# A change to a kernel

A Trainium2 kernel in raw Bass. Each change is traced through the code before it is run; then its result is given, and at the end why.

## The inputs

From the reference program:

~~~python
D_MODEL = 1024
BATCH = 1
SEQ = 256
DEPTH = 1
DEC_BATCH = 1
DEC_SEQ = 1024
PAST_LEN = 256
GRID_W = 64
EPS = 1e-6
D_HY = 512
HY_SHORT = 3
N_BANDS = 8
FILT_EMB = 1 + 2 * N_BANDS
FILT_HID = 64
DECAY_SLOW = -math.log(1e-2) / 1.5
DECAY_FAST = -math.log(1e-2) / 0.3
D_FN = 512
N_FN_GROUPS = 4
FN_GROUP = D_FN // N_FN_GROUPS
D_RG = 1024
N_RG_BLOCKS = 8
RG_BLOCK = D_RG // N_RG_BLOCKS
RG_CONV = 4
RG_C = 8.0
D_FF = -(-8 * D_MODEL // (3 * 256)) * 256
D_IN = 3 * D_HY + D_FN + 2 * D_RG + 3 * D_MODEL
SPLITS = (3 * D_HY, 3 * D_HY + D_FN, 3 * D_HY + D_FN + D_RG, 3 * D_HY + D_FN + 2 * D_RG)
kernel_name = 'hybrid_hyena_fnet_rglru_prefix_step'
_drawn_inputs = setup_inputs
def setup_inputs(seed: int = 0) -> dict:
    key = jax.random.key(seed)
    ks = iter(jax.random.split(key, 48))
    def nrm(shape, scale):
        return jax.random.normal(next(ks), shape, jnp.float32) * scale
    D = D_MODEL
    lam_u = jax.random.uniform(next(ks), (DEPTH, 2, D_RG), jnp.float32, 0.9, 0.999)
    return {
        'x_prompt': nrm((BATCH, SEQ, D), 1.0),
        'x_sample': nrm((DEC_BATCH, DEC_SEQ, D), 1.0),
        'c': nrm((DEC_BATCH, D), 1.0),
        'state_rglru': nrm((DEC_BATCH, DEPTH, 2, D_RG), 0.5),
        'c_ctx': nrm((D,), 1.0),
        'norm1_g': 1.0 + nrm((DEPTH, D), 0.02),
        'norm2_g': 1.0 + nrm((DEPTH, D), 0.02),
        'w_ada': nrm((DEPTH, D, 6 * D), 0.5 * D ** -0.5),
        'b_ada': nrm((DEPTH, 6 * D), 0.01),
        'w_in': nrm((DEPTH, D, D_IN), D ** -0.5),
        'hy_conv_w': nrm((DEPTH, HY_SHORT, 3 * D_HY), HY_SHORT ** -0.5),
        'hy_conv_b': nrm((DEPTH, 3 * D_HY), 0.01),
        'hy_f_w1': nrm((DEPTH, FILT_EMB, FILT_HID), FILT_EMB ** -0.5),
        'hy_f_b1': nrm((DEPTH, FILT_HID), 0.1),
        'hy_f_w2': nrm((DEPTH, FILT_HID, FILT_HID), FILT_HID ** -0.5),
        'hy_f_b2': nrm((DEPTH, FILT_HID), 0.1),
        'hy_f_w3': nrm((DEPTH, FILT_HID, 4 * D_HY), FILT_HID ** -0.5),
        'hy_f_freq': 1.0 + nrm((DEPTH, FILT_HID), 0.1),
        'hy_bias': nrm((DEPTH, 2, D_HY), 0.1),
        'w_a': nrm((DEPTH, D_HY, D), D_HY ** -0.5),
        'w_b': nrm((DEPTH, D_FN, D), D_FN ** -0.5),
        'rg_conv_w': nrm((DEPTH, RG_CONV, D_RG), RG_CONV ** -0.5),
        'rg_conv_b': nrm((DEPTH, D_RG), 0.01),
        'rg_wr': nrm((DEPTH, 2, N_RG_BLOCKS, RG_BLOCK, RG_BLOCK), RG_BLOCK ** -0.5),
        'rg_br': nrm((DEPTH, 2, D_RG), 0.01),
        'rg_wi': nrm((DEPTH, 2, N_RG_BLOCKS, RG_BLOCK, RG_BLOCK), RG_BLOCK ** -0.5),
        'rg_bi': nrm((DEPTH, 2, D_RG), 0.01),
        'rg_lam': jnp.log(lam_u) - jnp.log1p(-lam_u),
        'w_c': nrm((DEPTH, D_RG, D), D_RG ** -0.5),
        'w_o': nrm((DEPTH, D, D), D ** -0.5),
        'w_gu': nrm((DEPTH, D, 2 * D_FF), D ** -0.5),
        'w_down': nrm((DEPTH, D_FF, D), D_FF ** -0.5),
        'final_g': 1.0 + nrm((D,), 0.02),
    }
def setup_inputs(seed=0):
    import zlib
    import numpy as np
    out = dict(_drawn_inputs(seed))
    spreads = {}
    factors = {'state_rglru': 8.0,
     'norm1_g': 3.687,
     'norm2_g': 8.0,
     'rg_br': 29.325,
     'rg_bi': 26.166,
     'final_g': 7.554,
     'rg_conv_b': 6.258}
    for name, (base, spread) in spreads.items():
        noise = np.random.default_rng([zlib.crc32(name.encode()), seed]).standard_normal(out[name].shape)
        drawn = base * np.exp(spread * noise) if base else spread * noise
        out[name] = __import__('jax').numpy.asarray(drawn.astype(out[name].dtype))
    for name, factor in factors.items():
        out[name] = (out[name] * factor).astype(out[name].dtype)
    return out
~~~

## The kernel

This version passes the check below. Parts that the changes do not touch are left out, as marked.

~~~python
import math
from contextlib import ExitStack
import numpy as np
import concourse.bass as bass
from concourse import mybir
F32 = mybir.dt.float32
F32R = mybir.dt.float32r
ALU = mybir.AluOpType
ACT = mybir.ActivationFunctionType
AX_X = mybir.AxisListType.X
P = 128
D = 1024
KD = D // P
LAT, CTX = 1024, 256
T = LAT + CTX
NL, NC = LAT // P, CTX // P
NT = NL + NC
PIECES = [(0, 512, 0), (512, 1024, 0), (1024, 1280, 1)]
# ... lines 19 to 22 left out
FF = D_FF // P
# ... lines 24 to 40 left out
V_N1, V_N2, V_FG, V_BADA = 0, KD, 2 * KD, 3 * KD
V_HY = V_BADA + 48
# ... lines 43 to 45 left out
V_ALL = V_SEL + 2
R_MATS = 512
R_CONV, R_CONVB, R_BR, R_BI, R_ST = 0, 4, 5, 7, 9
# ... lines 49 to 60 left out
HALF = 512
# ... lines 62 to 64 left out
DOWN_FIRST, DOWN_STEP = 2, 4
DOWN_GROUPS = [list(range(0, DOWN_FIRST))] + [list(range(d, d + DOWN_STEP)) for d in range(DOWN_FIRST, FF, DOWN_STEP)]
# ... lines 67 to 170 left out
        self.eng, self.sem, self.n = eng, sem, 0
# ... lines 172 to 231 left out
def inverse_places(buf):
    def at(name, a=None, b=None):
        part = 0 if "re" in name else 1
        if a is not None:
            lo, hi = 2 * (a - 1) + part, 2 * (b - 1) + part
            return buf[:, lo:hi + 1:2, :] if a < b else buf[:, lo:hi - 1:-2, :]
# ... lines 238 to 241 left out
    return at
HAS_IMAG = [1 <= q <= 7 or q == 10 for q in range(FH)]
IMAG_AT = {q: (19 if q == 10 else 11 + q) for q in range(FH) if HAS_IMAG[q]}
# ... lines 245 to 250 stand in the diff
    with ctx:
        def sem(name):
            return ctx.enter_context(nc.semaphore(name))
        def sb(stack, name, shape, dt=F32):
            return stack.enter_context(nc.sbuf_tensor(name, shape, dt))
        w_raw = [sb(ctx, f"w_raw{s}", [P, D]) for s in range(2)]
        w_hi = [sb(ctx, f"w_hi{s}", [P, D], F32R) for s in range(2)]
        w_lo = [sb(ctx, f"w_lo{s}", [P, D], F32R) for s in range(2)]
# ... lines 259 to 266 left out
        vec = sb(ctx, "vec", [P, V_ALL])
# ... lines 268 to 281 left out
        banks = ctx.enter_context(nc.psum_tensor("ps", [P, 8 * 512], F32))
        ps = [banks[:, 512 * b:512 * b + 512] for b in range(8)]
# ... lines 284 to 329 left out
        xr_lo.append(sb(st, "xr_lo1", [P, CTX], F32R))
# ... lines 331 to 362 left out
        x1 = sb(low_stack, "x1", [P, KD, T])
        st = ExitStack()
        wo_first = [sb(st, "wo_first0", [P, D], F32R)]
# ... lines 366 to 369 left out
        early = ExitStack()
        sb(early, "under_zraw3", [P, 512])
        zraw3 = sb(early, "zraw3", [P, T])
        early.close()
        early = ExitStack()
        wo_first.append(sb(early, "wo_first1", [P, D], F32R))
        early.close()
        st.close()
        st = ExitStack()
        sb(st, "under_sq_end", [P, D])
# ... lines 380 to 382 left out
        sb(st, "under_sq_first", [P, 136 + D])
        sq_first = sb(st, "sq_first", [P, HALF])
        sq_ctx = sb(st, "sq_ctx", [P, CTX])
# ... lines 386 to 388 left out
        def norm2_u(p, k):
            return x1[:, KD - 1, (k % 2) * CTX:(k % 2 + 1) * CTX] if p else u_st[:, k, :]
        def sq_slot(p, i):
            if p < 2:
                return sq_o[:, :]
            return sq_o[:, (i % 2) * CTX:(i % 2 + 1) * CTX]
# ... lines 395 to 397 left out
        sb(st, "under_u_hi", [P, D])
        u_hi, u_lo = sb(st, "u_hi", [P, D], F32R), sb(st, "u_lo", [P, D], F32R)
        s34_hi, s34_lo = sb(st, "s34_hi", [P, D], F32R), sb(st, "s34_lo", [P, D], F32R)
        s_raw = sb(st, "s_raw", [P, 2, HALF])
        p1_s = sb(st, "p1_s", [P, HALF])
        sb(st, "under_u2_s", [P, 136 + D])
# ... lines 404 to 407 left out
        sb(st, "under_act_raw1", [P, 4 * D])
# ... lines 409 to 414 left out
        wf_hi = list(w_hi) + [sb(st, f"wf_hi{s}", [P, D], F32R) for s in range(2, 6)]
        wf_lo = list(w_lo) + [sb(st, f"wf_lo{s}", [P, D], F32R) for s in range(2, 6)]
        last = ExitStack()
        wo_last = [sb(last, f"wo_last{s}", [P, D], F32R) for s in range(2)]
# ... lines 419 to 426 left out
        act_v = x1[:, KD - 1, :]
# ... lines 428 to 430 left out
        B11 = [(h_hi[:, i, 0:HALF], h_lo[:, i, 0:HALF]) for i in range(KH)]
        B21 = [(h_hi[:, KH + i, 0:HALF], h_lo[:, KH + i, 0:HALF]) for i in range(KH)]
        T1 = [(h_hi[:, i, HALF:LAT], h_lo[:, i, HALF:LAT]) for i in range(KH)]
        T2 = [(h_hi[:, KH + i, HALF:LAT], h_lo[:, KH + i, HALF:LAT]) for i in range(KH)]
# ... lines 435 to 440 stand in the diff
            early_sems.append(early_stack.enter_context(nc.semaphore(name)))
            return early_sems[-1]
        vec_in, consts_in, cvec_in = sem("vec_in"), early("consts_in"), early("cvec_in")
        ident_in = sem("ident_in")
        filt1_in, filt_in = early("filt1_in"), early("filt_in")
        x_loaded = [sem(f"x_loaded{k}") for k in range(KD)]
        ada_in = [early(f"ada_in{s}") for s in range(ADA_FIRST)]
        raw_in = [sem(f"raw_in{s}") for s in range(2)]
        decay_in, w3_in = early("decay_in"), early("w3_in")
        rpack_in = [early(f"rpack_in{s}") for s in range(2)]
        fn_const_in, fn_in, hy_const_in = early("fn_const_in"), early("fn_in"), early("hy_const_in")
# ... lines 452 to 459 stand in the diff
        proj_done = [sem(f"proj_done{b}") for b in range(3)]
        proj_free = [sem(f"proj_free{b}") for b in range(3)]
        mix_done = [sem(f"mix_done{b}") for b in range(MIX_BANKS)]
        mix_free = [sem(f"mix_free{b}") for b in range(MIX_BANKS)]
# ... lines 464 to 468 left out
        csilu_set = early("csilu_set")
        arg_ready = early("arg_ready")
        sin_ready = early("sin_ready")
        ada_row_ready = early("ada_row_ready")
        mod_ready = early("mod_ready")
        sp_ready = early("sp_ready")
        sp_act = early("sp_act")
        sq_ready = sem("sq_ready")
        x_sq_summed = early("x_sq_summed")
        rms_ready, diag_ready, norm_ready = early("rms_ready"), early("diag_ready"), early("norm_ready")
        f_bias_set = early("f_bias_set")
        u_ready, hi_ready, h_ready = early("u_ready"), early("hi_ready"), early("h_ready")
        u_act = early("u_act")
        rin_zero = early("rin_zero")
        hy_base, hy_conved = early("hy_base"), sem("hy_conved")
        taps_ready, taps_sq = early("taps_ready"), early("taps_sq")
        ss_ready = early("ss_ready")
        fa_ready = early("fa_ready")
        k_ready = early("k_ready")
        xr_ready, xr_used = early("xr_ready"), early("xr_used")
        xr_rounded, xr_split, r_split = early("xr_rounded"), early("xr_split"), early("r_split")
        a2_ready = early("a2_ready")
        m2_ready, root_ready = early("m2_ready"), early("root_ready")
        zc_ready, scan_steps = sem("zc_ready"), early("scan_steps")
        fna_ready = early("fna_ready")
        hya_ready = early("hya_ready")
# ... lines 495 to 525 left out
        ahi_ready, act_ready = sem("ahi_ready"), sem("act_ready")
        down_split = sem("down_split")
        f_done = [sem(f"f_done{b}") for b in range(8)]
        f_free = [sem(f"f_free{b}") for b in range(8)]
# ... lines 530 to 536 stand in the diff
        TURN_UNIT = 5 + ROWS_FIRST
        u_setup = MixUnits([0] * MIX_BANKS, 6 + ROWS_FIRST)
        u_taps = MixUnits(u_setup.after(1), 5)
        u1 = MixUnits(u_taps.after(1), 1 + 1 + 3 + 5 + 3 + 1)
# ... lines 541 to 547 left out
        LAST_GROUP = len(DOWN_GROUPS) - 1
# ... lines 549 to 551 left out
        END_RSTD = (ps[4][:, 0:512], ps[5][:, 0:512], ps[6][:, 0:256])
# ... lines 553 to 602 left out
        def _(sp):
            def load_tile(t, slot):
                sp.dma_start(w_raw[slot][:], stream[t]).then_inc(raw_in[slot], 16)
# ... lines 606 to 612 left out
            sp.dma_start(vec[:], dr["vec"]).then_inc(vec_in, 16)
# ... lines 614 to 626 left out
            for stored in (k_stored, za_stored, zb_stored, zc_stored, gate_stored, hy_stored[0], hy_stored[1]):
                sp.sem_inc(stored, 16)
            sp.sem_inc(zc_stored, 16)
# ... lines 630 to 638 left out
            def l1_pass(i, last):
# ... lines 640 to 644 left out
                sp.dma_start(dr["hy_s"][2 * i + 1], hout[1][:]).then_inc(hy_stored[1], 16)
                if not last:
# ... lines 647 to 651 left out
                    sp.dma_start(dr["hy_s"][2 * i + 2], hout[0][:]).then_inc(hy_stored[0], 16)
                sp.wait_ge(k_ready, i + 1)
                sp.dma_start(dr["k_s"][i], kstage[:]).then_inc(k_stored, 16)
# ... lines 655 to 658 left out
            sp.dma_start(dr["hy_s"][0], hout[0][:]).then_inc(hy_stored[0], 16)
# ... lines 660 to 662 left out
            def l2_chunk(n):
# ... lines 664 to 680 left out
                if n:
                    sp.wait_ge(zc_stored, 16 * n + 16)
                    sp.dma_start(dr["zc_s"][n - 1], g_ry[1 - s][:]).then_inc(zc_stored, 16)
            for s in range(2):
                sp.wait_ge(hy_stored[s], 16 * (1 + TILES_L1 // 2))
# ... lines 686 to 688 left out
            sp.wait_ge(k_stored, 16 * 9)
# ... lines 690 to 693 left out
            def load_z(n, src):
                buf, loaded, _, splits = raw_z(n)
# ... lines 696 to 713 left out
            def l3_pass(c, first, last):
                t = 6 * c + L3_TILE0
                for order in range(2):
                    load_ahead(t + 3 * order, 3 * order % 2)
                    store_gate(c, 3 * order)
                    if first and order == 0:
                        sp.wait_ge(zc_ready, KD + 1)
                        sp.wait_ge(zc_stored, 16 * KD + 16)
                        sp.dma_start(dr["zc_s"][KD - 1], g_ry[1][:]).then_inc(zc_stored, 16)
                        sp.dma_start(dr["state_out"], fin[:]).then_inc(y_stored, 16)
                        sp.wait_ge(zc_stored, 16 * (2 + KD))
# ... lines 725 to 780 left out
            for m in range(KD):
                sp.wait_ge(m_split, m + 1)
                sp.dma_start(x1[:, m, :], dr["x"][m]).then_inc(x_loaded[m], 16)
                load_ahead(OUT_TILE0 + 16 + m, m % 2)
            def load_unit(j, first=False):
# ... lines 786 to 790 left out
                sp.dma_start(w_raw[0][:], stream[2 * j + (MIX_TILES + 2)]).then_inc(raw_in[0], 16)
                sp.wait_ge(u_split, j + 1)
                sp.dma_start(w_raw[1][:], stream[2 * j + (MIX_TILES + 3)]).then_inc(raw_in[1], 16)
# ... lines 794 to 809 left out
            for d, h in enumerate((h_hi, h_lo)):
                raw = h[:, 0:3, 0:HALF].bitcast(F32)
                for k, (a, e, _) in enumerate(PIECES):
                    sp.dma_start(raw[:, k, 0:e - a], dr["act_s"][d][:, a:e]).then_inc(row_loaded[d], 16)
            for d in DOWN_GROUPS[1][0:2]:
# ... lines 815 to 820 left out
            for d in range(DOWN_FIRST, FF):
# ... lines 822 to 824 left out
                sp.dma_start(act_raw[n % RAW_SLOTS][:], dr["act_s"][d]).then_inc(act_in[n % RAW_SLOTS], 16)
                if d not in DOWN_GROUPS[1][0:2]:
                    sp.wait_ge(down_split, d - 1)
                    load_tile(DOWN_TILE0 + d, d % 2)
# ... lines 829 to 835 stand in the diff
        def _(pool):
            nc.gpsimd.memset(csilu[:, :, 2:QUAD], 0.0).then_inc(csilu_set, 1)
            nc.gpsimd.memset(ones[:], 1.0).then_inc(consts_set, 1)
            nc.gpsimd.memset(eps[:], EPS).then_inc(consts_set, 1)
# ... lines 840 to 845 left out
            def split(t, slot, hi, lo):
                pool.wait_ge(raw_in[slot % 2], t * 8 + (16 - 8 * (slot % 2)))
                nc.gpsimd.tensor_tensor(hi[:], w_raw[slot % 2][:], zero_col[:].to_broadcast([P, D]),
                                        ALU.add).then_inc(pool_step, 1)
                pool.wait_ge(pool_step, t + (1 + len(r_done)))
                nc.gpsimd.tensor_tensor(lo[:], w_raw[slot % 2][:], hi[:].bitcast(F32),
# ... lines 852 to 878 left out
            for n in range(2, len(chunks)):
                t = OUT_TILE0 + n
                pool.wait_ge(*branch_done(sum(chunks[:n - 1]) - 1, 2))
                split(t, n % 2, w_hi[n % 2], w_lo[n % 2])
            for m in range(TILES_O):
                if m in (1, 2):
                    pool.wait_ge(*branch_done(sum(chunks[:len(chunks) - 2 + m]) - 1, 2))
                split(OUT_TILE0 + len(chunks) + m, m, wo_hi[m], wo_lo[m])
            def halves(raw, hi, lo, made, count):
                nc.gpsimd.tensor_tensor(hi[:], raw[:], zero_col[:].to_broadcast([P, D]), ALU.add).then_inc(pool_hi, 1)
                pool.wait_ge(pool_hi, count)
                nc.gpsimd.tensor_tensor(lo[:], raw[:], hi[:].bitcast(F32), ALU.subtract).then_inc(made, 1)
            def remainder(src, hi, lo, made):
                nc.gpsimd.tensor_tensor(lo, src, hi.bitcast(F32), ALU.subtract).then_inc(made, 1)
# ... lines 893 to 910 left out
            halves(w_raw[0], w_hi[0], w_lo[0], g_split, 1)
            pool.wait_ge(raw_in[1], raw0 + 16)
            g_raw = [w_raw[0][:, 0:HALF], w_raw[0][:, HALF:D]]
            u_raw = [w_raw[1][:, 0:HALF], w_raw[1][:, HALF:D]]
# ... lines 915 to 924 left out
            remainder(w_raw[1][:, HALF:D], w_hi[1][:, 0:HALF], w_lo[1][:, 0:HALF], pool_hi)
            pool.wait_ge(pool_hi, 4)
            remainder(w_raw[0][:, 0:HALF], w_hi[1][:, HALF:D], w_lo[1][:, HALF:D], s12_split)
# ... lines 928 to 936 left out
            remainder(w_raw[1][:], u_hi[:], u_lo[:], u_split)
# ... lines 938 to 940 left out
            remainder(w_raw[0][:, HALF:D], s34_hi[:, HALF:D], s34_lo[:, HALF:D], s34_split)
            pool.wait_ge(g_rounded, 1)
            remainder(w_raw[0][:], w_hi[0][:], w_lo[0][:], g_split)
# ... lines 944 to 946 left out
            remainder(w_raw[1][:], u_hi[:], u_lo[:], u_split)
            pool.wait_ge(s34_rounded, 2)
            remainder(s_flat, s34_hi[:], s34_lo[:], s34_split)
            with pool.Fori(2, UNITS) as j:
                pool.wait_ge(raw_in[0], 16 * j + (raw0 + 16))
                pool.wait_ge(cg_done, j)
                halves(w_raw[0], w_hi[0], w_lo[0], g_split, 2 * j + 2)
# ... lines 954 to 958 left out
                halves(w_raw[1], u_hi, u_lo, u_split, 2 * j + 3)
                pool.wait_ge(s34_rounded, j + 1)
                remainder(s_flat, s34_hi[:], s34_lo[:], s34_split)
            for d in range(FF):
# ... lines 963 to 972 left out
                pool.wait_ge(raw_in[d % 2], raw0 + 16 * UNITS + 16 + 16 * (d // 2) + 16 * (d % 2))
                hi, lo = down_slots(g)[d if g == 0 else (d - DOWN_FIRST) % DOWN_STEP]
                if g == 1:
                    pool.wait_ge(down_rounded, d - DOWN_FIRST + 1)
# ... lines 977 to 982 stand in the diff
            def split_product(out, w_pair, x_pair, first, last, onto=False):
                mm(out, w_pair[0], x_pair[0], start=first, stop=False, skip_group_check=onto)
                mm(out, w_pair[0], x_pair[1], start=False, stop=False, skip_group_check=onto)
                return mm(out, w_pair[1], x_pair[0], start=False, stop=last, skip_group_check=onto)
            def projection(use, ws, xs, cols, made=None, pieces=(0, 1, 2)):
                for b in pieces:
                    a, e, _ = PIECES[b]
                    pe.wait_ge(proj_free[b], use)
                    for k, (w, x) in enumerate(zip(ws, xs)):
# ... lines 992 to 1005 left out
            def ada_row_unit(units, it, j, slots, loads):
                out, done = mix_unit(units, it, j)
                for n, slot in enumerate(slots):
# ... lines 1009 to 1014 left out
            def ada_turn_unit(units, it, j, rows, at, width):
                out, done = mix_unit(units, it, j)
                pe.wait_ge(ada_row_ready, rows)
                for q in range(width // P):
                    ins = mm(out[:, 2 * q:2 * q + 2], ada_row[:, at + q * P:at + (q + 1) * P],
                             vec[:, V_SEL:V_SEL + 2], start=True, stop=True)
                ins.then_inc(done, 1)
            def filter_layer(layer, w_at, rows_at):
                for j, (a, e) in enumerate(HALF_PIECES):
# ... lines 1024 to 1030 left out
            def row_turn(r):
# ... lines 1032 to 1035 left out
                for q in range(4):
                    ins = mm(mix(b)[:, 8 * r + 2 * q:8 * r + 2 * q + 2], ada_rows[r][:, q * P:(q + 1) * P],
                             vec[:, V_SEL:V_SEL + 2], start=True, stop=True)
# ... lines 1039 to 1055 left out
            for b, (a, e, _) in enumerate(PIECES):
# ... lines 1057 to 1067 left out
            def fwd_unit(units, it, j, qs, imag, a_buf, mats):
                out, done = mix_unit(units, it, j)
                for s, q in enumerate(qs):
# ... lines 1071 to 1074 left out
                    for n, (m, part) in enumerate(terms):
# ... lines 1076 to 1078 left out
            def taps_units(units, it, j0, loads):
                pe.wait_ge(w3_in, loads)
                for group in ((0, 1), (2, 3), (4,)):
                    banks_of = [mix_unit(units, it, j0 + j) for j in group]
                    for s in range(2):
                        for half, j in enumerate(group):
# ... lines 1085 to 1145 left out
            def l2_pair(m, first):
                for s in range(2):
# ... lines 1148 to 1155 left out
                    for j in range(12):
                        out, done = mix_unit(u2, m, RG_UNIT[s] + j)
                        a, e, _ = PIECES[j % 3]
# ... lines 1159 to 1231 left out
            def first_unit():
# ... lines 1233 to 1235 left out
                for i, k in enumerate(Z_ORDER[0:4]):
                    pe.wait_ge(z_split, i + 1)
                    hi, lo = z2_pairs[k]
# ... lines 1239 to 1280 left out
            def norm2_sum(p):
                a, e, _ = PIECES[p]
# ... lines 1283 to 1288 left out
            def out_part(p, b, m, k0, k1):
                a, e, _ = PIECES[p]
# ... lines 1291 to 1389 left out
            def down(g, p, m):
                a, e, _ = PIECES[p]
# ... lines 1392 to 1405 left out
            def end_sum(p):
# ... lines 1407 to 1409 left out
                a, e, _ = PIECES[p]
# ... lines 1411 to 1414 left out
            def end_rstd(p):
                pe.wait_ge(diag3_ready, p + 1)
                pe.wait_ge(f_free[4 + p], 3 * LAST_GROUP)
                a, e, _ = PIECES[p]
                ins = mm(END_RSTD[p], ones[:], diag_end[:, 0:(e - a) // P, :].rearrange("p t m -> p (t m)"),
                         start=True, stop=True)
                ins.then_inc(rstd3_ready, 1)
# ... lines 1422 to 1432 left out
        def _(act):
# ... lines 1434 to 1446 left out
            def take_filter(layer):
# ... lines 1448 to 1450 left out
                for j, (a, e) in enumerate(HALF_PIECES):
                    src, free = take_mix(u_setup, 0, FILT_UNIT[2 * layer + j])
                    fn(arg[:, a:e], src[:, 0:e - a], ACT.Identity, bias=f_bias[:, layer:layer + 1],
                       scale=f_vec[:, 2:3]).then_inc(free, 1)
# ... lines 1455 to 1476 left out
            fn(rstd_ctx, ps[2][:, 0:CTX], ACT.Copy).then_inc(proj_free[2], 1)
# ... lines 1478 to 1489 left out
            for p, (a, e, seq) in enumerate(PIECES):
                for k in range(KD):
                    n = KD * p + k
                    if U_BY_ACT[n]:
                        if n >= 2:
                            act.wait_ge(h_ready, n - 1)
                        fn(u_t[n % 2][:, 0:e - a], x_in[:, k, a:e], ACT.Identity, bias=mod[:, k, seq:seq + 1],
                           scale=norm_a[:, k, seq:seq + 1]).then_inc(u_act, 1)
                    if p < 2:
                        fn(h_hi[:, k, a:e], x_in[:, k, a:e], ACT.Identity, bias=mod[:, k, seq:seq + 1],
                           scale=norm_a[:, k, seq:seq + 1]).then_inc(hi_ready, 1)
# ... lines 1501 to 1505 left out
            def conv_base(tile, s):
                act.wait_ge(hy_stored[s], 8 * tile + (16 - 8 * s))
                act.wait_ge(proj_done[0], tile + 2)
                act.wait_ge(proj_done[1], tile + 2)
                fn(hout[s][:, 0:LAT], banks[:, 0:LAT], ACT.Identity, bias=vec[:, bass.ds(4 * tile + (V_HY + 3), 1)],
                   scale=vec[:, bass.ds(4 * tile + (V_HY + 1), 1)]).then_inc(hy_base, 1)
                act.wait_ge(vec_in, 16)
                act.wait_ge(proj_done[2], tile + 2)
                fn(hout[s][:, LAT:T], ps[2][:, 0:CTX], ACT.Identity, bias=vec[:, bass.ds(4 * tile + (V_HY + 3), 1)],
                   scale=vec[:, bass.ds(4 * tile + (V_HY + 1), 1)]).then_inc(hy_base, 1)
            def into_padded(use, dst, pieces=(0, 1, 2)):
                for b in pieces:
# ... lines 1518 to 1520 left out
                    fn(dst[:, at:at + e - a], src[:, 0:e - a], ACT.Copy).then_inc(free, 1)
            def taps_squares(i):
                act.wait_ge(taps_ready, i + 1)
                act.wait_ge(k_stored, 16 * i + 16)
                fn(taps_sq_b, taps[:, :, :, :].rearrange("p n d c -> p (n d) c"), ACT.Square).then_inc(taps_sq, 1)
            def take_k(units, it, unit, j, imag):
                src, free = take_mix(units, it, unit)
                base = FH * imag + 4 * j
                fn(kstage[:, base:base + 4, :].rearrange("p a c -> p (a c)"), src, ACT.Copy).then_inc(free, 1)
# ... lines 1530 to 1564 left out
            act.wait_ge(k_stored, 16 * 9)
            def take_fnet_channels(c):
                for j in range(5):
                    src, free = take_mix(u2, c, FN1_UNIT + j)
                    fn(fn_c[:, 2 * j:2 * j + 2, :, :].rearrange("p a b c -> p (a b c)"), src[:, 0:512],
                       ACT.Copy).then_inc(free, 1)
            def take_fnet_tokens(c):
                for j in range(3):
# ... lines 1573 to 1581 left out
                    fn(dst, src, ACT.Copy).then_inc(free, 1)
            def l2_pair(m, first, last=False):
                for s in range(2):
# ... lines 1585 to 1592 left out
                    fn(xr_hi[:], xr[:], ACT.Copy).then_inc(xr_rounded, 1)
                    act.wait_ge(zc_stored, 16 * n + 16)
# ... lines 1595 to 1597 left out
                    for q in range(2):
                        act.wait_ge(hy_stored[q], 16 * (1 + TILES_L1 // 2))
                    for j in range(12):
                        d, which = j // 6, j // 3 % 2
                        a, e, _ = PIECES[j % 3]
# ... lines 1603 to 1626 left out
            def conv_first_tap(n, s, loads):
# ... lines 1628 to 1631 left out
                for a, e, seq in SEQS:
                    at = (PAD_CTX if seq else PAD_LAT) - 2
                    fn(xr[:, a:e], rin[:, at:at + e - a], ACT.Identity, bias=rpack[s][:, R_CONVB:R_CONVB + 1],
                       scale=rpack[s][:, R_CONV:R_CONV + 1]).then_inc(hy_base, 1)
# ... lines 1636 to 1639 left out
            def round_z(n):
                raw, loaded, count, _ = raw_z(n)
                act.wait_ge(loaded, count)
                dst = h_hi[:, n - 4, :] if 4 <= n < 12 else z2_hi[:, n % 12, :]
                fn(dst, raw[:], ACT.Copy).then_inc(zhi_ready, 1)
            def l3_pass(c, first, last):
                for order in range(2):
                    j0 = 14 * order
                    def gate(g, pieces=(0, 1, 2)):
                        n = 3 * order + g
                        act.wait_ge(gate_stored, 96 * c + 16 * (n + 1))
                        for b in pieces:
                            a, e, _ = PIECES[b]
# ... lines 1653 to 1663 left out
                    for j in range(3):
                        src, free = take_mix(u3, c, j0 + j)
                        w = min(4, NT - 4 * j)
                        fn(ztok[:, 4 * j:4 * j + w, :].rearrange("p a c -> p (a c)"), src[:, 0:w * P],
                           ACT.Copy).then_inc(free, 1)
                    gate(1, (0, 1, 2) if first and order == 0 else (2,))
                    gate(2, (0,))
                    for j in range(6):
# ... lines 1672 to 1674 left out
                        fn(part[:, at, :], src[:].rearrange("p (a c) -> p a c", a=4), ACT.Copy).then_inc(free, 1)
                    gate(2, (1,))
                    src, free = take_mix(u3, c, j0 + 9)
                    fn(hy_y[:, 16:20, :].rearrange("p a c -> p (a c)"), src[:], ACT.Copy).then_inc(free, 1)
                    by_pair = hy_y[:, :, :].rearrange("p (f b) c -> p f (b c)", b=2)
                    for j, pair in enumerate(PAIRS):
# ... lines 1681 to 1686 left out
                        fn(by_pair[:, at:at + 3:2, :], src[:].rearrange("p (a x) -> p a x", a=2),
                           ACT.Copy).then_inc(free, 1)
# ... lines 1689 to 1707 left out
            for m in range(KD):
                act.wait_ge(side_used, KD + m + 1)
                fn(h_hi[:, m, :], x1[:, m, :], ACT.Copy).then_inc(mhi_ready, 1)
            raw0 = 8 * MIX_TILES
            def norm2_root(p):
                a, e, _ = PIECES[p]
                b = NORM_BANKS[p]
                act.wait_ge(mix_done[b], out_base[b] + 1)
                fn(mix(b)[:, 0:e - a], mix(b)[:, 0:e - a], ACT.Sqrt, bias=eps[:, 0:1],
                   scale=1.0 / D).then_inc(mix_free[b], 1)
# ... lines 1718 to 1731 left out
            def round_t1(i):
                act.wait_ge(t1_made, i + 1)
                fn(T1[i][0], u_st[:, i, :], ACT.Copy).then_inc(t1_hi, 1)
# ... lines 1735 to 1737 left out
            def round_t3(i):
# ... lines 1739 to 1741 left out
                fn(T3[i][0], t_ab[:, i % 2, :], ACT.Identity, bias=vec[:, DIFF + i:DIFF + i + 1]).then_inc(t3_hi, 1)
            def round_t4(i):
                act.wait_ge(t4_made, i + 1)
                wo_free((7, 0)[i // 2])
                fn(T4[i][0], u_st[:, KH + i, :], ACT.Copy).then_inc(t4_hi, 1)
# ... lines 1747 to 1749 left out
            for p, (a, e, _) in enumerate(PIECES):
                for i, m in enumerate(OUT_ORDER[p]):
# ... lines 1752 to 1757 left out
                    fn(sq_slot(p, i) if i else sq_sum[p], x1[:, m, a:e], ACT.Square).then_inc(sq_ready, 1)
# ... lines 1759 to 1764 left out
                    if p == 2:
                        if i == 0:
                            norm2_root(1)
                        if i == 2:
# ... lines 1769 to 1771 left out
                            fn(w_hi[1][:, HALF:D], w_raw[0][:, 0:HALF], ACT.Copy).then_inc(s12_rounded, 1)
# ... lines 1773 to 1778 left out
            fn(p1_s[:], ps[BANK_A][:, 0:HALF], ACT.Copy).then_inc(a_snapped, 1)
# ... lines 1780 to 1784 left out
            fn(u_hi[:], w_raw[1][:], ACT.Copy).then_inc(u_rounded, 1)
# ... lines 1786 to 1793 left out
            def u2_snapshot(j, first=False):
# ... lines 1795 to 1797 left out
                fn(u2_s[:], ps[BANK_A][:, 0:HALF], ACT.Copy).then_inc(a_snapped, 1)
            def round_s12(j):
                act.wait_ge(s12_made, j + 1)
                fn(w_hi[1][:], s_flat, ACT.Copy).then_inc(s12_rounded, 1)
            def gate_context(j):
                act.wait_ge(cg_done, j + 1)
                fn(act_v[:, LAT:T], ps[BANK_CG][:, 0:CTX], ACT.Silu).then_inc(cg_silu, 1)
            def gate_second(j):
# ... lines 1806 to 1808 left out
                fn(act_v[:, 0:HALF], ps[BANK_A][:, 0:HALF], ACT.Copy).then_inc(a_snapped, 1)
            def up_unit(j):
                act.wait_ge(s34_made, j)
                act.wait_ge(a_done, 3 * j)
                fn(s34_hi[:], s_flat, ACT.Copy).then_inc(s34_rounded, 1)
                act.wait_ge(a_done, 3 * j + 1)
                act.wait_ge(acts_made, 3 * j)
                fn(p1_s[:], ps[BANK_A][:, 0:HALF], ACT.Copy).then_inc(a_snapped, 1)
                act.wait_ge(d_done, 2 * j + 1)
                act.wait_ge(acts_stored, 16 * j)
                fn(act_v[:, HALF:LAT], ps[BANK_D][:, 0:HALF], ACT.Copy).then_inc(p5_snapped, 1)
# ... lines 1820 to 1823 left out
            own(fn(s34_hi[:, 0:HALF], u2_s[:], ACT.Copy))
            fn(s34_hi[:, HALF:D], w_raw[0][:, HALF:D], ACT.Copy).then_inc(s34_rounded, 1)
# ... lines 1826 to 1828 left out
            fn(act_v[:, HALF:LAT], ps[BANK_D][:, 0:HALF], ACT.Copy).then_inc(p5_snapped, 1)
# ... lines 1830 to 1835 left out
            fn(w_hi[0][:], w_raw[0][:], ACT.Copy).then_inc(g_rounded, 1)
# ... lines 1837 to 1839 left out
            fn(u_hi[:], w_raw[1][:], ACT.Copy).then_inc(u_rounded, 1)
# ... lines 1841 to 1849 left out
            def act_round_first(d):
                hi = h_hi[:, act_row(d), :]
# ... lines 1852 to 1854 left out
                fn(hi[:, 0:LAT].rearrange("p (a c) -> p a c", a=2), raw[:, 0:2, :], ACT.Copy).then_inc(ahi_ready, 1)
                fn(hi[:, LAT:T], raw[:, 2, 0:CTX], ACT.Copy).then_inc(ahi_ready, 1)
# ... lines 1857 to 1859 left out
            for d in range(DOWN_FIRST, FF):
# ... lines 1861 to 1869 left out
                fn(h_hi[:, act_row(d), :], act_raw[n % RAW_SLOTS][:], ACT.Copy).then_inc(ahi_ready, 1)
                if g == 1:
                    act.wait_ge(raw_in[d % 2], raw0 + 16 * UNITS + 16 + 16 * (d // 2) + 16 * (d % 2))
                    fn(down_slots(g)[n][0][:], w_raw[d % 2][:], ACT.Copy).then_inc(down_rounded, 1)
            def end_square(p, k):
                a, e, _ = PIECES[p]
# ... lines 1876 to 1882 left out
                fn(dst, x1[:, k, a:e], ACT.Square).then_inc(sq3_ready, 1)
            def end_root(p):
                a, e, _ = PIECES[p]
                act.wait_ge(ms3_ready, p + 1)
                fn(rstd_end[:, a // 64:e // 64], END_SUM[p], ACT.Sqrt, bias=eps[:, 0:1],
                   scale=1.0 / D).then_inc(root3_ready, 1)
            def end_diag(p):
                a, e, _ = PIECES[p]
                act.wait_ge(recip3_ready, p + 1)
                if p:
                    act.wait_ge(rstd3_ready, p)
                else:
                    act.wait_ge(ident_in, 32)
                for t in range((e - a) // P):
# ... lines 1897 to 1902 stand in the diff
                    end_square(p, k)
                    if p and k == 2:
# ... lines 1905 to 1912 stand in the diff
            bf = Butterfly(dve, own)
            tt, ts, stt = nc.vector.tensor_tensor, nc.vector.tensor_scalar, nc.vector.scalar_tensor_tensor
            def take_mix(units, it, j):
                b = units.bank(j)
# ... lines 1917 to 1939 left out
            def softplus(part):
                w = [sp_w[:, n, :] for n in range(6)]
                if part == 0:
                    dve.wait_ge(vec_in, 16)
                    lam = vec[:, V_LAM:V_LAM + 16]
# ... lines 1945 to 1974 left out
            def ada_add(units, it, j, group, n):
                src, free = take_mix(units, it, j)
                tt(mod[:, bass.ds(2 * group, n), :], src[:, 0:2 * n].rearrange("p (a b) -> p a b", a=n),
                   vec[:, bass.ds(2 * group + V_BADA, n)].unsqueeze(2).to_broadcast([P, n, 2]),
# ... lines 1979 to 1982 left out
            for p in range(2):
                a, e, _ = PIECES[p]
# ... lines 1985 to 1992 left out
            own(tt(mod[:, 0:4 * ROWS_FIRST, :], src[:, 0:8 * ROWS_FIRST].rearrange("p (a b) -> p a b", b=2),
                   vec[:, V_BADA:V_BADA + 4 * ROWS_FIRST].unsqueeze(2).to_broadcast([P, 4 * ROWS_FIRST, 2]), ALU.add))
            dve.sem_inc(free, 1)
            dve.sem_inc(mod_ready, ROWS_FIRST)
            def norm_scale(gain, scale_chunk):
                for s in range(2):
                    own(stt(norm_a[:, :, s], mod[:, scale_chunk:scale_chunk + KD, s], 1.0,
                            vec[:, gain:gain + KD], ALU.add, ALU.mult))
            def norm_piece(p, x, root, u_at, shift_chunk, made, rounded, ready):
                a, e, seq = PIECES[p]
# ... lines 2003 to 2217 left out
            dve.wait_ge(k_stored, 16 * 9)
# ... lines 2219 to 2224 left out
            def split_z(n):
# ... lines 2226 to 2229 left out
                if 4 <= n < 12:
                    hi, lo = h_hi[:, n - 4, :], h_lo[:, n - 4, :]
                else:
                    hi, lo = z2_hi[:, n % 12, :], z2_lo[:, n % 12, :]
                tt(lo, raw_z(n)[0][:], hi.bitcast(F32), ALU.subtract).then_inc(z_split, 1)
            def take_branch(job, m):
# ... lines 2236 to 2241 left out
                if job >= 8:
                    for b in range(3):
                        dve.wait_ge(*branch_free(job, b))
                    tt(x1[:, m, :], x1[:, m, :], side[job % 2][:], ALU.add).then_inc(side_used, 1)
# ... lines 2246 to 2308 left out
            def split_merged(m):
                dve.wait_ge(mhi_ready, m + 1)
                tt(h_lo[:, m, :], x1[:, m, :], h_hi[:, m, :].bitcast(F32), ALU.subtract).then_inc(m_split, 1)
# ... lines 2312 to 2339 left out
            def add_square(p, i):
                a, e, _ = PIECES[p]
# ... lines 2342 to 2345 left out
            def norm2_root(p):
                a, e, _ = PIECES[p]
# ... lines 2348 to 2414 left out
            for p, (a, e, seq) in enumerate(PIECES):
                for i, m in enumerate(OUT_ORDER[p]):
# ... lines 2417 to 2420 left out
                    stt(x1[:, m, a:e], ps[b][:, 0:e - a], mod[:, 2 * KD + m, seq:seq + 1], x1[:, m, a:e],
# ... lines 2422 to 2457 left out
            def finish_context(j, before):
                dve.wait_ge(cg_silu, j + 1)
                dve.wait_ge(cu_done, j + 1)
                tt(act_v[:, LAT:T], act_v[:, LAT:T], ps[BANK_CU][:, 0:CTX], ALU.mult).then_inc(acts_made, 1)
# ... lines 2462 to 2499 left out
            def act_remainder(d):
                hi, lo = h_hi[:, act_row(d), :].bitcast(F32), h_lo[:, act_row(d), :]
                if d < DOWN_FIRST:
                    raw = (h_hi, h_lo)[d][:, 0:3, 0:HALF].bitcast(F32)
                    two = [x[:, 0:LAT].rearrange("p (a c) -> p a c", a=2) for x in (lo, hi)]
# ... lines 2505 to 2507 left out
                    tt(lo[:, LAT:T], raw[:, 2, 0:CTX], hi[:, LAT:T], ALU.subtract).then_inc(act_ready, 1)
                else:
                    dve.wait_ge(ahi_ready, split_count(d))
                    tt(lo, act_raw[(d - DOWN_FIRST) % RAW_SLOTS][:], hi, ALU.subtract).then_inc(act_ready, 1)
            def add_down(g, p, m):
                a, e, seq = PIECES[p]
# ... lines 2514 to 2517 left out
                stt(x1[:, m, a:e], ps[b][:, 0:e - a], mod[:, 5 * KD + m, seq:seq + 1], x1[:, m, a:e],
                    ALU.mult, ALU.add).then_inc(f_free[b], 1)
            for d in range(DOWN_FIRST):
# ... lines 2521 to 2527 stand in the diff
                        if KD * p + m in nexts:
                            act_remainder(nexts[KD * p + m])
            def add_square_end(p, k):
# ... lines 2531 to 2533 left out
                a, e, _ = PIECES[p]
                tt(sq_end_sum[p], sq_end_sum[p], sq_end[k % 2][:, 0:e - a], ALU.add).then_inc(sq3_summed, 1)
            def end_recip(p):
                a, e, _ = PIECES[p]
                dve.wait_ge(root3_ready, p + 1)
                nc.vector.reciprocal(rstd_end[:, a // 64:e // 64],
                                     rstd_end[:, a // 64:e // 64]).then_inc(recip3_ready, 1)
# ... lines 2541 to 2546 stand in the diff
                        ALU.mult).then_inc(y_out, 1)
            SCALE_AT = {0: (0, 1), 1: (2, 3), 2: (4, 5), 3: (6,), 4: (7,)}
            for p in range(3):
                for m in range(KD):
# ... lines 2551 to 2556 left out
                        end_recip(0)
                    if p == 2 and m == 3:
                        end_recip(1)
# ... lines 2560 to 2569 stand in the diff
    fwd = np.zeros((P, FH, 3, P))
    inv = np.zeros((P, FH, 3, P))
    for q in range(FH):
        n, f1 = (2 * LAT, q) if q < 9 else (2 * CTX, q - 9)
# ... lines 2574 to 2582 left out
    for m in range(NT):
        length, f1 = (LAT, m) if m < NL else (CTX, m - NL)
# ... lines 2585 to 2588 left out
def filter_constants():
# ... lines 2590 to 2592 left out
    for length in (LAT, CTX):
# ... lines 2594 to 2602 left out
def tiles(w):
    n = w.shape[1] // P
    return w.reshape(KD, P, n, P).transpose(2, 1, 0, 3).reshape(n, P, D)
def kernel(x_prompt, x_sample, c, state_rglru, c_ctx, norm1_g, norm2_g, w_ada, b_ada, w_in,
# ... lines 2607 to 2616 left out
    t_in = tiles(np.asarray(w_in)[0])
    order = list(range(16)) + [x for n in range(8) for x in (16 + n, 24 + n)] + list(range(32, 56))
    def narrow(w, rows):
        return w.reshape(4, P, KD, P)[:, :, rows].reshape(4, P, 4, 2, P).transpose(2, 1, 3, 0, 4).reshape(4, P, D)
    t_gu, t_down = tiles(np.asarray(w_gu)[0]), np.asarray(w_down)[0].reshape(FF, P, D)
    ffn = [x for j in range(UNITS) for x in (t_gu[j], t_gu[FF + j])] + list(t_down)
    weights = np.concatenate([t_in[order], narrow(np.asarray(w_b)[0], BRANCH_ORDER), tiles(np.asarray(w_c)[0]),
                              narrow(np.asarray(w_a)[0], list(range(KD))), tiles(np.asarray(w_o)[0]), np.stack(ffn)], axis=0)
# ... lines 2625 to 2632 left out
    vec = np.concatenate([columns(np.asarray(norm1_g)[0]), columns(np.asarray(norm2_g)[0]),
# ... lines 2634 to 2642 left out
    arrays = {
# ... lines 2644 to 2648 left out
        "vec": vec,
# ... lines 2650 to 2675 left out
~~~

## The check

Each version is built for the chip and then run in the instruction-level simulator with its race detector on. The run must end, and the outputs must be finite and agree with the reference within bounds. A version can fail by a data race, a semaphore race, a deadlock, NaN or inf, wrong values, a read of memory that it has not written, or a refusal by the build. The simulator fills memory that was never written with NaN and refuses most reads of bytes that still belong to an earlier tile. The race detector takes semaphore waits and drains, with what follows from them, as order. Queue order serves between TensorE's matmuls and transposes, except in the row-tile case below; on another engine it does not order a compute instruction's write after an earlier compute instruction's read, whatever the distance. It also counts as data races, when nothing orders them, two engines on one PSUM bank and 32-partition quadrant, reads included; two matmuls from different row tiles of one tiling mode into one bank and quadrant; and two Pool instructions in which different Q7 cores both read or both write the same 16 partitions, the cores being counted from each operand's start partition. A wait on an engine's compute instruction covers its earlier compute instructions. Most reads of SBUF or PSUM bytes last written under another tensor's name are refused, padding included.

## Change 1, to the kernel above

~~~diff
--- before.py
+++ after.py
@@ -245,6 +245,10 @@
 SINGLES = (0, 8, 9, 11)
 PAIRS = [(2, 4), (6, 10), (1, 3), (5, 7)]
 BLOCKS = [((0, 2, 4, 6), slice(0, 8, 2)), ((8, 9, 10, 11), slice(8, 12)), ((1, 3, 5, 7), slice(1, 8, 2))]
+POOL_SCALED = [(1, 5), (1, 6), (1, 7), (2, 6), (2, 7)]
+def scaled_before(p, k, by_pool):
+    tiles = [(q, i) for q in range(3) for i in range(8) if (q, i) < (p, k)]
+    return sum((t in POOL_SCALED) == by_pool for t in tiles)
 BRANCH_ORDER = [2, 7, 0, 1, 3, 4, 5, 6]
 def build_program(nc, dr):
     ctx = ExitStack()
@@ -435,6 +439,7 @@
         B22 = [quarter(3 + i // 2, i) for i in range(KH)]
         T3 = [quarter(5 + i // 2, i) for i in range(KH)]
         T4 = [quarter((7, 0)[i // 2], i) for i in range(KH)]
+        rstd_sbuf = {1: w_raw[1][:, HALF:D], 2: w_raw[1][:, CTX:2 * CTX]}
         sq_end_sum = [w_raw[0][:, 0:512], w_raw[0][:, 512:1024], w_raw[1][:, 0:256]]
         early_sems, early_stack = [], ExitStack()
         def early(name):
@@ -452,8 +457,8 @@
         v_in, xg_in, k_in = sem("v_in"), early("xg_in"), early("k_in")
         side_in = [sem(f"side_in{s}") for s in range(2)]
         zraw_in, zraw3_in = [sem(f"zraw_in{s}") for s in range(2)], sem("zraw3_in")
-        hy_stored = [sem(f"hy_stored{s}") for s in range(2)]
-        k_stored, zc_stored = sem("k_stored"), sem("zc_stored")
+        hy_stored = [early(f"hy_stored{s}") for s in range(2)]
+        k_stored, zc_stored = early("k_stored"), sem("zc_stored")
         zb_stored, za_stored, gate_stored = sem("zb_stored"), sem("za_stored"), sem("gate_stored")
         y_stored = sem("y_stored")
         split_done = sem("split_done")
@@ -530,7 +535,8 @@
         sq3_ready, sq3_summed = sem("sq3_ready"), sem("sq3_summed")
         ms3_ready, root3_ready, recip3_ready = sem("ms3_ready"), sem("root3_ready"), sem("recip3_ready")
         diag3_ready, rstd3_ready = sem("diag3_ready"), sem("rstd3_ready")
-        y_out = sem("y_out")
+        y_out, y_pool = sem("y_out"), sem("y_pool")
+        end_gained, rstd_copied = sem("end_gained"), sem("rstd_copied")
         FILT_UNIT = (0, 1, 2, 3)
         SQUARES_UNIT = 4
         ROW_UNIT = tuple(range(5, 5 + ROWS_FIRST))
@@ -829,7 +835,9 @@
             Y_PARTS = ((8,), (4, 8), (2, 4, 6, 8))
             for p, (a, e, _) in enumerate(PIECES):
                 for lo, hi in zip((0,) + Y_PARTS[p], Y_PARTS[p]):
-                    sp.wait_ge(y_out, KD * p + hi)
+                    sp.wait_ge(y_out, scaled_before(p, hi, False))
+                    if scaled_before(p, hi, True):
+                        sp.wait_ge(y_pool, scaled_before(p, hi, True))
                     sp.dma_start(dr["y"][:, lo:hi, a:e], x1[:, lo:hi, a:e]).then_inc(y_stored, 16)
             sp.wait_ge(y_stored, 16 + 16 * sum(len(parts) for parts in Y_PARTS))
         @block.gpsimd
@@ -977,6 +985,11 @@
                     remainder(w_raw[d % 2][:], hi[:], lo[:], down_split)
                 else:
                     halves(w_raw[d % 2], hi, lo, down_split, 2 * UNITS + 2 + d - (DOWN_STEP if g else 0))
+            for n, (p, k) in enumerate(POOL_SCALED):
+                a, e, _ = PIECES[p]
+                pool.wait_ge(end_gained, n + 1)
+                pool.wait_ge(rstd_copied, p)
+                nc.gpsimd.tensor_tensor(x1[:, k, a:e], x1[:, k, a:e], rstd_sbuf[p], ALU.mult).then_inc(y_pool, 1)
         @block.tensor
         def _(pe):
             mm = nc.tensor.matmul
@@ -1897,6 +1910,12 @@
                     at = a // 64 + 2 * t
                     ins = fn(diag_end[:, t, :], ident_end[:], ACT.Copy, scale=rstd_end[:, at:at + 1])
                 ins.then_inc(diag3_ready, 1)
+            def end_gain(p, k):
+                a, e, _ = PIECES[p]
+                fn(x1[:, k, a:e], x1[:, k, a:e], ACT.Copy, scale=vec[:, V_FG + k:V_FG + k + 1]).then_inc(end_gained, 1)
+            def copy_rstd(p):
+                act.wait_ge(rstd3_ready, p + 1)
+                fn(rstd_sbuf[p], END_RSTD[p], ACT.Copy).then_inc(rstd_copied, 1)
             act.wait_ge(down_split, FF)
             for p in range(3):
                 for k in range(KD):
@@ -1905,8 +1924,15 @@
                         end_root(p - 1)
                     if p and k == 4:
                         end_diag(p - 1)
+                    if p == 2 and k in (1, 3, 5):
+                        end_gain(1, 5 + k // 2)
+                    if p == 2 and k == 6:
+                        copy_rstd(1)
+            end_gain(2, 6)
+            end_gain(2, 7)
             end_root(2)
             end_diag(2)
+            copy_rstd(2)
         @block.vector
         def _(dve):
             own = Chain(dve, dve_step)
@@ -2521,7 +2547,7 @@
                 act_remainder(d)
             finish_second(LAST)
             for g in range(LAST_GROUP):
-                nexts = dict(zip((10, 14, 18, 22) if g == 0 else (2, 5, 8, 11), DOWN_GROUPS[g + 1]))
+                nexts = dict(zip((10, 13, 16, 19) if g == 0 else (2, 5, 8, 11), DOWN_GROUPS[g + 1]))
                 for p in range(3):
                     for m in range(KD):
                         add_down(g, p, m)
@@ -2541,6 +2567,8 @@
             def end_scale(p, ks):
                 a, e, _ = PIECES[p]
                 dve.wait_ge(rstd3_ready, p + 1)
+                if p:
+                    dve.wait_ge(rstd_copied, p)
                 for k in ks:
                     dve.wait_ge(sq3_ready, KD * p + k + 1)
                     stt(x1[:, k, a:e], x1[:, k, a:e], vec[:, V_FG + k:V_FG + k + 1], END_RSTD[p], ALU.mult,
@@ -2560,10 +2588,10 @@
                     if p == 2:
                         end_scale(0, SCALE_AT.get(m, ()))
             add_square_end(2, KD - 1)
-            end_scale(1, range(0, 5))
+            end_scale(1, range(0, 2))
             end_recip(2)
-            end_scale(1, range(5, KD))
-            end_scale(2, range(KD))
+            end_scale(1, range(2, 5))
+            end_scale(2, range(0, 6))
 def dft_constants():
     f64 = np.float64
     p = np.arange(P, dtype=f64)
~~~

### Trace

1. The diff, hunk by hunk.
 - POOL_SCALED lists five tiles, (1,5), (1,6), (1,7), (2,6), (2,7), and `scaled_before` counts earlier tiles.
 - `rstd_sbuf` names w_raw[1] columns 512:1024 for piece 1 and 256:512 for piece 2.
 - hy_stored[0], hy_stored[1] and k_stored move from `sem` to `early`.
 - New semaphores: y_pool, end_gained, rstd_copied.
 - SP output waits use y_out and y_pool.
 - Pool gains five in-place multiplies on x1.
 - ACT gains `end_gain` (in place on x1) and `copy_rstd` (PSUM to w_raw[1]).
 - DVE: `nexts` becomes (10, 13, 16, 19); `end_scale` waits on rstd_copied; its ranges shrink and are reordered.

2. Counts in `scaled_before`. All 8 tiles of piece 0 are DVE's, so y_out waits for 8 and no y_pool wait appears. For p=1, hi=4 gives 12 and 0; hi=8 gives 13 and 3. For p=2, hi=2, 4, 6 give 15, 17, 19 with 3 on y_pool; hi=8 gives 19 and 5. DVE issues piece 0, then (1,0..1), (1,2..4), (2,0..5), a total of 8+5+6=19 in tile order. Pool's order is POOL_SCALED's order. Each count therefore names the right tiles.

3. Space in w_raw[1]. sq_end_sum[2] is columns 0:256, rstd_sbuf[2] is 256:512, rstd_sbuf[1] is 512:1024: disjoint. The name is the same w_raw tensor, held in `ctx`. Could a weight still be read there when `copy_rstd` writes? ACT passes `act.wait_ge(down_split, FF)`, and every increment of down_split comes after Pool's use of the slot. ACT's own rounding reads for g == 1 carry down_rounded, which Pool awaits before the remainder that increments down_split. That path closes it, including the ACT read.

4. Semaphores moved to `early`. The printed uses include `act.wait_ge(k_stored, 16 * 9)`, the hy_stored waits in `l2_pair`, and SP's hy_stored waits. Other early semaphores, such as xg_in and hy_const_in, serve the Hyena work that follows. The line that clears the early ones is left out; nothing printed shows a later use of the moved three. Three leave the permanent set and three join it.

5. PSUM. `copy_rstd(1)` reads ps[5] and `copy_rstd(2)` reads ps[6]. DVE reads END_RSTD[1] only after `dve.wait_ge(rstd_copied, p)` with p=1, and END_RSTD[2] after rstd_copied reaches 2. DVE's piece-0 scaling reads ps[4], another bank. PE's write precedes both through rstd3_ready. Engines are thus kept apart per bank.

6. Pool operands. The Trainium skill says GpSimd cannot touch PSUM; `rstd_sbuf[p]` is SBUF, and so is x1. Widths match: 512 for piece 1 and 256 for piece 2. Pool waits end_gained at n+1 and rstd_copied at p, so both operands are written first. All operands start at partition 0, so each core keeps its own partitions.

7. Can the new waits form a cycle? `copy_rstd(1)` at p=2, k=6 awaits rstd3_ready 2, which needs diag3_ready 2 from ACT's `end_diag(1)` at k=4, which needs recip3_ready 2 from DVE at p=2, m=3. All precede on their queues. PE's order around `end_rstd(1)` is left out. DVE's `end_scale(1, range(0, 2))` awaits rstd_copied 1, issued by ACT before its `end_root(2)`. No cycle appears in the printed lines. The earlier `nexts` places, 13, 16, 19 instead of 14, 18, 22, only pull forward remainders that wait on ahi_ready; the ACT waits feeding them are left out.

8. `end_gain` writes x1 in place. Who read those columns before? `end_square(p, k)` on ACT: `fn(dst, x1[:, k, a:e], ACT.Square).then_inc(sq3_ready, 1)`. For piece 1, does anything order the Square of (1,5) before the Copy that overwrites it? At p=2, k=1 ACT has passed `end_square(2, 1)`, whose exact waits (1876 to 1882) are left out. It reuses a slot of sq_end[k % 2] that (1,7) used, so a wait on DVE's sq3_summed for (1,7) is expected there, and that would cover the earlier Squares. The same reasoning would cover (1,6) and (1,7), issued at k=3 and k=5.

9. Piece 2 has no such gap. The last loop trip is p=2, k=7: `end_square(2, 7)` reads x1[:, 7, 1024:1280]. None of the conditions k==2, k==4, k in (1, 3, 5), k==6 holds. The next instructions are `end_gain(2, 6)` and `end_gain(2, 7)`. Their body is one line, `fn(x1[:, k, a:e], x1[:, k, a:e], ACT.Copy, scale=...).then_inc(end_gained, 1)`, with no wait in it.

10. Is the read of (2,7) ordered before the write by anything else? A wait on sq3_ready at 24 would do it, but ACT executes none between the two. DVE's `add_square_end(2, KD - 1)` consumes that Square, yet its sq3_summed result reaches ACT only through the mean, PE and `end_root(2)`, which follows both gains. Whatever waits `end_square(2, 7)` itself begins with precede its read and cannot cover it. The Trainium skill states that ScalarE's queue is strict FIFO, but the check says that queue order on an engine other than TensorE does not order a write after an earlier read, at any distance. The pair is Square reading x1[:, 7, 1024:1280] and Copy writing the same bytes, unordered.

11. (2,6) is similar. Its Square is issued one trip earlier; the slot reused by (2,7) belongs to (2,5), so a slot wait at k=7 covers only (2,5). `copy_rstd(1)` waits on a chain begun by `end_diag(1)` at k=4, before Square (2,6). That leaves (2,6) likely exposed also; its hidden waits do not affect (2,7).

12. Weighing. Counts, operands, PSUM banks, buffer placement and printed wait cycles close. The unseen clear of early semaphores and PE's tail order are small doubts. The write of x1 piece 2 by `end_gain(2, 7)` after `end_square(2, 7)`'s read has no wait on any schedule, and the values would probably still be right. The forecast is that the race detector reports a data race on x1 in ACT's final lines.

Verdict before the run: it fails with a data race (chance of passing: 7 in 100).

### Result

The version passed the check. It also gave the right result on a Trainium2 chip.

## Why change 1 passed

A near version failed with a data race:

~~~text
PsumBankConflict: PSUM bank conflict (core 0): DVE READ(ps) and the earlier Activation READ(ps) both use PSUM bank 6, partitions 0-31, and nothing orders them: the earlier instruction is Activation instruction #965 and engine DVE is only synchronized with Activation instructions through #964.
Prior Instruction I-10407 : ACT Activation wait:S[rstd3_ready]>=3 out=[dt.float32@w_raw1_set+256:[[1024, 128], [1, 256]]] in=[dt.float32@ps_set+3072:[[4096, 128], [1, 256]], 0, 1, 0] func=ActivationFunctionType.Copy  update:S[rstd_copied]++1
[cut]
~~~

From that version to this one:

~~~diff
--- before.py
+++ after.py
@@ -2568,4 +2568,6 @@
                 a, e, _ = PIECES[p]
                 dve.wait_ge(rstd3_ready, p + 1)
+                if p:
+                    dve.wait_ge(rstd_copied, p)
                 for k in ks:
                     dve.wait_ge(sq3_ready, KD * p + k + 1)
~~~

The place where it could most easily have broken is PSUM bank 6. `copy_rstd(2)` on ACT runs `fn(rstd_sbuf[p], END_RSTD[p], ACT.Copy)`, reading ps[6], and DVE's `end_scale(2, range(0, 6))` reads the same END_RSTD[2]. Both start from rstd3_ready at 3, which orders each after the PE write but not after the other.

The line that keeps it right is `dve.wait_ge(rstd_copied, p)` under `if p:`. With p=2 DVE reads only after both copies are done; with p=1 the same line asks the same for ps[5], where DVE's preceding `add_square_end(2, KD - 1)` likely already waits for a Square that ACT issues after `copy_rstd(1)`.

The near version differs only in lacking those two lines. Its message names Activation #965, with wait rstd3_ready>=3, input ps at 3072 (512*6) and output w_raw1 at 256, which is `copy_rstd(2)`. DVE was synchronized only through #964, likely the last instruction of `end_diag(2)`, reached through rstd3_ready. The message and the PSUM page agree that two engines reading one bank and quadrant collide; the page says reads against reads are included. The near version on a chip: not run.

For `end_gain(2, 7)` after `end_square(2, 7)`, the run reported nothing. Likely the in-place form matters, since the Copy reads the very bytes it overwrites; no message confirms this.

The trace in hindsight. What went wrong is the forecast of a report, drawn from step 10: "The pair is Square reading x1[:, 7, 1024:1280] and Copy writing the same bytes, unordered." It assumed that the stated rule about a write after an earlier read on one queue settles an in-place Copy, and step 11 repeated this for (2,6).

The printed `fn(x1[:, k, a:e], x1[:, k, a:e], ACT.Copy, ...)` shows input and output identical to the Square's input. The PSUM page gives ScalarE a strict FIFO, and the ScalarE page gives every function the same per-element rate, so each element is likely read by the Square, then by the Copy, then written. Step 10 cited the FIFO but left the Copy's own read unweighed; the result shows only that the pair was not flagged.

Step 12 forecast that the race detector would report this pair, which the run refutes; that no wait stands between the two still agrees with the printed lines. Step 5 had already named the real hazard and its closing line. The counts in step 2 (8, 12, 13, 15, 17, 19 on y_out; 3 and 5 on y_pool) recount correctly.

To carry over. When a change makes a second engine read a PSUM bank that another engine also reads, check for a wait between the two readers, since a shared wait on the producer does not separate them. An in-place overwrite after a same-engine read of exactly the same bytes was not flagged here; that does not excuse a write that is not in place.
